# A change to a kernel

A Trainium2 kernel in Tile for eight cores. Each change is traced through the code before it is run; then its result is given, and at the end why.

## The inputs

From the reference program:

~~~python
D_MODEL = 1024
BATCH = 1
SEQ = 2048
DEPTH = 1
CTX_LEN = 256
GRID_W = 64
D_INNER = 2 * D_MODEL
W_POOL = D_INNER // 2
W_SSD = D_INNER - W_POOL
POOL_WINDOWS = (2, 4, 8, 16)
N_POOL_GROUPS = len(POOL_WINDOWS)
POOL_GROUP_W = W_POOL // N_POOL_GROUPS
SSD_HEADDIM = 64
SSD_HEADS = W_SSD // SSD_HEADDIM
SSD_GROUPS = 4
SSD_HEADS_PER_GROUP = SSD_HEADS // SSD_GROUPS
D_STATE = 128
D_CONV = 4
CONV_LEFT = D_CONV // 2
CHUNK = 128
N_DIR = 2
GN = SSD_GROUPS * D_STATE
CONV_DIM = W_SSD + 2 * GN
OFF_POOL_Z = W_POOL
OFF_SSD_Z = 2 * W_POOL
OFF_XBC = 2 * W_POOL + W_SSD
OFF_DT = OFF_XBC + CONV_DIM
PROJ_DIM = OFF_DT + N_DIR * SSD_HEADS
EPS = 1e-6
kernel_name = "hybrid_pool_ssd_prefix_dit_block"
_first_inputs = setup_float32
_narrow_inputs = setup_float32
~~~

The reference program's inputs, by name, type and shape, before any split over the cores:

~~~text
x: bfloat16 [1, 2048, 1024]
c: bfloat16 [1, 1024]
ctx: bfloat16 [1, 256, 1024]
c_ctx: bfloat16 [1024]
norm_w: bfloat16 [1, 1024]
w_ada: bfloat16 [1, 1024, 3072]
b_ada: bfloat16 [1, 3072]
w_in: bfloat16 [1, 1024, 5152]
conv_w: bfloat16 [1, 4, 2048]
conv_b: bfloat16 [1, 2048]
a_log: bfloat16 [1, 2, 16]
dt_bias: bfloat16 [1, 2, 16]
d_skip: bfloat16 [1, 16]
ssd_norm_w: bfloat16 [1, 1024]
pool_w: bfloat16 [1, 4, 256, 256]
pool_scale: bfloat16 [1, 1024]
w_out: bfloat16 [1, 2048, 1024]
final_norm_w: bfloat16 [1024]
~~~

## The kernel

This version passes the check below. Parts that the changes do not touch are left out, as marked.

~~~python
import ml_dtypes
import numpy as np
from concourse import bass, mybir
BF = mybir.dt.bfloat16
F32 = mybir.dt.float32
AF = mybir.ActivationFunctionType
OP = mybir.AluOpType
G8 = [list(range(8))]
ALL = ("core_a", "core_b", "hbm")
GRP = ("core_a", "core_b")
EPS = 1e-6
def input_shard_spec():
    return {
        "ctx": (None, ALL, None),
        "w_ada": (None, None, ALL),
        "b_ada": (None, ALL),
        "a_log": (None, None, GRP),
        "dt_bias": (None, None, GRP),
        "d_skip": (None, GRP),
        "pool_w": (None, GRP, None, "hbm"),
        "pool_scale": (None, ALL),
    }
def _tables():
    i = np.arange(128)
    ident = np.eye(128)
# ... lines 26 to 28 left out
    cf = np.concatenate([ident, uf, ub], 1).astype(np.float32)
    def box(n, w):
        m = np.zeros((n, n))
        for t in range(n):
            lo, hi = max(t - w // 2, 0), min(t + w - w // 2, n)
            m[lo:hi, t] = 1.0 / (hi - lo)
        return m
# ... lines 36 to 46 left out
def kernel(tc, ins, outs):
    nc = tc.nc
    out = outs[0]
    V, S, P, T = nc.vector, nc.scalar, nc.gpsimd, nc.tensor
    cb_np, cf_np, pool_np, hm_np = _tables()
    cb_d = nc.inline_tensor(cb_np, name="cb_table")
    cf_d = nc.inline_tensor(cf_np, name="cf_table")
    pool_d = nc.inline_tensor(pool_np, name="pool_table")
    half_d = nc.inline_tensor(hm_np, name="half_table")
    pid = nc.partition_id()
    g = pid // 2
    half = pid % 2
# ... lines 59 to 62 left out
    with contextlib.ExitStack() as es:
        big = es.enter_context(tc.tile_pool(name="big", bufs=1))
        sb = es.enter_context(tc.tile_pool(name="sb", bufs=1))
        dr = es.enter_context(tc.tile_pool(name="dr", bufs=1, space=bass.MemoryType.DRAM))
        ps = es.enter_context(tc.tile_pool(name="ps", bufs=1, space=bass.MemoryType.PSUM))
        def mm_ps(name="mm"):
            return ps.tile([128, 512], F32, name=name, tag="mm", bufs=4)
        def tr_ps(name="tr", dt=BF, n=1024):
            return ps.tile([128, n], dt, name=name, tag="tr", bufs=2)
        def sm_ps(name="sm"):
            return ps.tile([128, 512], F32, name=name, tag="sm", bufs=2)
        xc = big.tile([32, 1024], BF, name="xc", offset=130144)
        nc.sync.dma_start(out=xc[:], in_=ins["ctx"][0])
        rows1 = big.tile([27, 128], BF, name="rows1", offset=147552)
        S.dma_start(out=rows1[0:8, :], in_=ins["c"][0].rearrange("(k p) -> k p", p=128))
        S.dma_start(out=rows1[8:16, :], in_=ins["c_ctx"][:].rearrange("(k p) -> k p", p=128))
        S.dma_start(out=rows1[16:24, :], in_=ins["norm_w"][0].rearrange("(k p) -> k p", p=128))
        S.dma_start(out=rows1[24:27, :], in_=ins["b_ada"][0].rearrange("(k p) -> k p", p=128))
        cb = sb.tile([128, 384], BF, name="cb")
        nc.sync.dma_start(out=cb[:], in_=cb_d[:])
        xi = [big.tile([128, 1024], BF, name=f"xi{q}", offset=52800 + 2048 * q) for q in range(2)]
        for q in range(2):
            nc.sync.dma_start(out=xi[q][:], in_=x_in[0, bass.ds(pid * 128 + q * 1024, 128), :])
        wada = big.tile([128, 8, 384], BF, name="wada", offset=124000)
        nc.sync.dma_start(out=wada[:], in_=ins["w_ada"][0].rearrange("(k p) c -> p k c", p=128))
        warm = sb.tile([1, 8], F32, name="warm")
        V.memset(warm[:], 0.0)
        S.activation(warm[:], warm[:], AF.Silu)
        ident = cb[:, 0:128]
        cf = big.tile([128, 384], F32, name="cf", offset=144480)
        wu = big.tile([128, 8, 256], BF, name="wu", offset=115808)
        wraw = big.tile([128, 8, 904], BF, name="wraw", offset=66560)
        w_k = w_in[0].rearrange("(k p) c -> p k c", p=128)
        wdt32 = big.tile([128, 8, 32], BF, name="wdt32", offset=147040)
        nc.sync.dma_start(out=wraw[:, :, 264:520], in_=w_k[:, :, bass.ds(g * 256 + 3072, 256)])
        nc.sync.dma_start(out=wraw[:, :, 520:648], in_=w_k[:, :, bass.ds(g * 128 + 4096, 128)])
        nc.sync.dma_start(out=wdt32[:], in_=w_k[:, :, 5120:5152])
        nc.sync.dma_start(out=wraw[:, :, 8:264], in_=w_k[:, :, bass.ds(g * 256 + 2048, 256)])
        rows2 = big.tile([21, 128], BF, name="rows2", offset=147808)
        cw = ins["conv_w"][0]
        cbias = ins["conv_b"][0]
        nc.sync.dma_start(
            out=rows2[0:8, :], in_=cw[:, bass.ds(g * 256, 256)].rearrange("k (j p) -> k j p", p=128)
        )
        nc.sync.dma_start(out=rows2[8:12, :], in_=cw[:, bass.ds(g * 128 + 1024, 128)])
        nc.sync.dma_start(out=rows2[12:16, :], in_=cw[:, bass.ds(g * 128 + 1536, 128)])
        nc.sync.dma_start(
            out=rows2[16:18, :], in_=cbias[bass.ds(g * 256, 256)].rearrange("(j p) -> j p", p=128)
        )
        nc.sync.dma_start(
            out=rows2[18:19, :], in_=cbias[bass.ds(g * 128 + 1024, 128)].rearrange("(j p) -> j p", p=128)
        )
        nc.sync.dma_start(
            out=rows2[19:20, :], in_=cbias[bass.ds(g * 128 + 1536, 128)].rearrange("(j p) -> j p", p=128)
        )
        nc.sync.dma_start(out=rows2[20:21, :], in_=ins["pool_scale"][:])
        nwr = sb.tile([128, 256], BF, name="nwr")
        nc.sync.dma_start(
            out=nwr[:], in_=ins["ssd_norm_w"][0, bass.ds(g * 256, 256)].partition_broadcast(128)
        )
        cbr = sb.tile([1, 256], BF, name="cbr")
        nc.sync.dma_start(out=cbr[:], in_=cbias[bass.ds(g * 256, 256)].rearrange("(j p) -> j p", j=1))
        nc.sync.dma_start(out=wraw[:, :, 648:776], in_=w_k[:, :, bass.ds(g * 128 + 4608, 128)])
        dtb_in = sb.tile([1, 8], BF, name="dtb_in")
        nc.sync.dma_start(out=dtb_in[:], in_=ins["dt_bias"][:].rearrange("a d h -> a (d h)"))
        al_in = sb.tile([128, 8], BF, name="al_in")
        nc.sync.dma_start(out=al_in[:], in_=ins["a_log"][:].rearrange("a d h -> (a d h)").partition_broadcast(128))
        dsk_in = sb.tile([128, 4], BF, name="dsk_in")
        nc.sync.dma_start(out=dsk_in[:], in_=ins["d_skip"][0].partition_broadcast(128))
        hmask = sb.tile([128, 2], F32, name="hmask")
        nc.sync.dma_start(out=hmask[:], in_=half_d[bass.ds(half * 128, 128), :])
        nc.sync.dma_start(out=cf[:], in_=cf_d[:])
        nc.sync.dma_start(out=wu[:], in_=w_k[:, :, bass.ds(g * 256, 256)])
        wlin = big.tile([128, 2, 128], BF, name="wlin", offset=146528)
        nc.sync.dma_start(out=wlin[:], in_=ins["pool_w"][0, 0].rearrange("(k p) c -> p k c", p=128))
        nc.sync.dma_start(out=wraw[:, :, 776:904], in_=w_k[:, :, bass.ds(pid * 128 + 1024, 128)])
        ptab = sb.tile([128, 384], BF, name="ptab")
        nc.sync.dma_start(out=ptab[:], in_=pool_d[bass.ds(g * 128, 128), :])
        ones_f = big.tile([128, 128], F32, name="ones_f", offset=146016)
        P.memset(ones_f[:], 1.0)
        ones_b = sb.tile([128, 128], BF, name="ones_b")
        P.memset(ones_b[:], 1.0)
        t1 = tr_ps("t1")
        T.transpose(t1[:, 0:27], rows1[:], ident[0:27, 0:27])
        cols1 = sb.tile([128, 27], F32, name="cols1")
        V.tensor_copy(cols1[:], t1[:, 0:27])
        silc = sb.tile([128, 2, 8], BF, name="silc")
# ... lines 150 to 160 left out
        modo = sb.tile([128, 3, 2], F32, name="modo")
# ... lines 162 to 167 left out
        hms = big.tile([128, 9, 8, 132], BF, name="hms", offset=33792)
        hcT = big.tile([128, 8, 32], BF, name="hcT", offset=65088)
        junk = [big.tile([128, 1024], BF, name=f"junk{q}", offset=o) for q, o in ((0, 63040), (1, 140384))]
        xn = [big.tile([128, 1024], BF, name=f"xn{q}", offset=56896 + 2048 * q) for q in range(3)]
        ss = [sb.tile([128, 1], F32, name=f"ss{q}") for q in range(3)]
        rs = [sb.tile([128, 1], F32, name=f"rs{q}") for q in range(3)]
        def rsqrt(dst, x, n=2):
            np_, w = x.shape[0], x.shape[1]
            uid[0] += 1
            hx = sb.tile([128, w], F32, name=f"rq_h{uid[0]}", tag=f"rq_h{w}", bufs=2)
            y = sb.tile([128, w], F32, name=f"rq_y{uid[0]}", tag=f"rq_y{w}", bufs=2)
            t = sb.tile([128, w], F32, name=f"rq_t{uid[0]}", tag=f"rq_t{w}", bufs=2)
# ... lines 180 to 183 left out
            for i in range(n):
# ... lines 185 to 189 left out
                V.scalar_tensor_tensor(dst if i == n - 1 else y, t, 1.5, y, OP.add, OP.mult)
        def norm_rows(src, dst, np_, j):
            if j == 0:
                V.scalar_tensor_tensor(
                    junk[1][0:np_, :], src, 1.0 / 1024.0, src, OP.mult, OP.mult, accum_out=ss[j][0:np_, :]
                )
            else:
                S.activation(junk[0][0:np_, :], src, AF.Square, scale=1.0 / 32.0, accum_out=ss[j][0:np_, :])
            V.tensor_scalar(ss[j][0:np_, :], ss[j][0:np_, :], EPS, None, OP.add)
            rsqrt(rs[j][0:np_, :], ss[j][0:np_, :])
            V.tensor_scalar(dst, src, rs[j][0:np_, :], None, OP.mult)
# ... lines 201 to 226 left out
        modv = sb.tile([128, 24, 2], F32, name="modv")
        hmA = big.tile([128, 8, 8, 132], BF, name="hmA", offset=0)
        hmB = big.tile([128, 8, 8, 132], BF, name="hmB", offset=16896)
        hmc = big.tile([128, 8, 8, 32], BF, name="hmc", offset=132192)
        with tc.collective(
            replica_groups=G8, shared_outs=[modv[:], hmA[:], hmB[:], hmc[:]], sems=4, stream="in"
        ) as cc:
            i0 = cc.remote_dma_broadcast_einops(
                modv[:].rearrange("p (r m) c -> p r (m c)", r=8),
                modo[:].rearrange("p m c -> p (m c)"),
                remote_sem=cc.sems[0],
# ... lines 238 to 245 left out
            i2 = cc.remote_dma_broadcast_einops(
                hmA[:].rearrange("p r k t -> p r (k t)"),
                hf[:, 0:8, :],
                remote_sem=cc.sems[2],
                rearrange="R p S f -> S p R f",
            )
            i3 = cc.remote_dma_broadcast_einops(
                hmB[:].rearrange("p r k t -> p r (k t)"),
                hf[:, 1:9, :],
                remote_sem=cc.sems[3],
                rearrange="R p S f -> S p R f",
            )
            cc.wait_inc(cc.sems[0], i0, acquire=[modv[:]])
            cc.wait_inc(cc.sems[1], i1, acquire=[hmc[:]])
            cc.wait_inc(cc.sems[2], i2, acquire=[hmA[:]])
            cc.wait_inc(cc.sems[3], i3, acquire=[hmB[:]])
        t2 = tr_ps("t2")
        T.transpose(t2[:, 0:21], rows2[:], ident[0:21, 0:21])
        cols2 = sb.tile([128, 21], F32, name="cols2")
        V.tensor_copy(cols2[:], t2[:, 0:21])
        diag = big.tile([128, 16, 128], BF, name="diag", offset=97248)
        dcol = [[k * 2 for k in range(4)], [k * 2 + 1 for k in range(4)], [8, 9, 10, 11], [12, 13, 14, 15]]
        for ti in range(4):
            for k in range(4):
                j = dcol[ti][k]
                P.tensor_scalar(diag[:, ti * 4 + k, :], ident, cols2[:, j : j + 1], None, OP.mult)
        cbcol = [cols2[:, 16 + ti : 17 + ti] for ti in range(4)]
        diagd = sb.tile([128, 4, 128], BF, name="diagd")
        dsk = sb.tile([128, 4], F32, name="dsk")
        V.tensor_copy(dsk[:], dsk_in[:])
        for h in range(4):
            P.tensor_scalar(diagd[:, h, :], ident, dsk[:, h : h + 1], None, OP.mult)
        a8 = sb.tile([128, 8], F32, name="a8")
        sh_b = sb.tile([128, 8, 2], BF, name="sh_b")
        V.tensor_copy(sh_b[:], modv[:, 0:8, :])
        A = sb.tile([128, 2, 8], F32, name="A")
        for c_ in range(2):
            V.scalar_tensor_tensor(A[:, c_, :], modv[:, 8:16, c_], 1.0, cols1[:, 16:24], OP.add, OP.mult)
        V.tensor_copy(
            wraw[:, :, 0:8].rearrange("p k (d h) -> p k d h", d=2),
            wdt32[:].rearrange("p k (d h) -> p k d h", d=2)[:, :, :, bass.ds(g * 4, 4)],
        )
        wctx = big.tile([128, 8, 384], BF, name="wctx", offset=81024)
        wdtc = big.tile([128, 8, 8], BF, name="wdtc", offset=148064)
        wlat = big.tile([128, 8, 904], BF, name="wlat", offset=101344)
        V.tensor_tensor(
            wdtc[:], wraw[:, :, 0:8], A[:, 1, :].unsqueeze(2).broadcast_to([128, 8, 8]), OP.mult
        )
        for k in range(8):
            S.activation(wctx[:, k, :], wraw[:, k, 264:648], AF.Copy, scale=A[:, 1, k : k + 1])
        for k in range(8):
            V.tensor_scalar(wlat[:, k, 0:264], wraw[:, k, 0:264], A[:, 0, k : k + 1], None, OP.mult)
        for k in range(8):
            V.tensor_scalar(wlat[:, k, 264:776], wraw[:, k, 264:776], A[:, 0, k : k + 1], None, OP.mult)
        bcol_ps = sm_ps("bcol_ps")
        ccols = [264, 392, 520, 648, 776]
# ... lines 302 to 310 left out
        bcol = sb.tile([128, 5, 2], F32, name="bcol")
# ... lines 312 to 322 left out
        brow_zs = sb.tile([1, 264], BF, name="brow_zs")
        V.memset(brow_zs[:, 0:8], 0.0)
        V.tensor_copy(brow_zs[:, 8:264], brow_ps[0:1, 16:272])
        dtrow = sb.tile([1, 2, 8], F32, name="dtrow")
        V.tensor_tensor(
            dtrow[:],
            brow_ps[0:1, 0:16].rearrange("p (c m) -> p c m", c=2),
            dtb_in[:].unsqueeze(1).broadcast_to([1, 2, 8]),
            OP.add,
        )
        dtb_ps = sm_ps("dtb_ps")
        T.matmul(dtb_ps[:, 0:16], ones_f[0:1, :], dtrow[:].rearrange("p c m -> p (c m)"), start=True, stop=True)
        dtb = sb.tile([128, 2, 8], F32, name="dtb")
        V.tensor_copy(dtb[:], dtb_ps[:, 0:16])
        for k in range(8):
            V.tensor_scalar(wlat[:, k, 776:904], wraw[:, k, 776:904], A[:, 0, k : k + 1], None, OP.mult)
        hal = sb.tile([128, 8, 4], BF, name="hal")
        P.tensor_copy(hal[:, :, 0:2], hmA[:, 7, :, 128:130])
        P.tensor_copy(hal[:, :, 2:3], hmA[:, 0, :, 130:131])
        hmn = big.tile([128, 8, 256], BF, name="hmn", offset=136288)
        V.tensor_copy(hmn[:].rearrange("p k (r t) -> p r k t", r=8), hmc[:])
        uT = [big.tile([128, 1027], BF, name=f"uT{t}", offset=87296 + 2080 * t) for t in range(4)]
        uTc = [big.tile([128, 259], BF, name=f"uTc{t}", offset=95616 + 544 * t) for t in range(3)]
        for t in range(3):
            P.memset(uTc[t][:, 0:2], 0.0)
            P.memset(uTc[t][:, 258:259], 0.0)
            pc = mm_ps("pc")
            for k in range(8):
                T.matmul(
# ... lines 352 to 356 left out
                )
            V.tensor_scalar(uTc[t][:, 2:258], pc[:, 0:256], bcol[:, t, 1:2], None, OP.add)
        dtv = sb.tile([128, 10, 8], F32, name="dtv")
        zs = sb.tile([128, 8, 256], BF, name="zs")
        for i in range(10):
            pz = mm_ps("pz")
            for k in range(8):
                if i < 2:
                    T.matmul(
                        pz[:, 0:8], hmn[:, k, i * 128 : i * 128 + 128], wdtc[:, k, :], start=(k == 0), stop=(k == 7)
                    )
                else:
                    T.matmul(
                        pz[:, 0:264], hmA[:, i - 2, k, 0:128], wlat[:, k, 0:264], start=(k == 0), stop=False
                    )
            if i >= 2:
# ... lines 373 to 376 left out
        dta = sb.tile([128, 10, 8], F32, name="dta")
        e_ = sb.tile([128, 10, 8], F32, name="e_")
        lg = sb.tile([128, 10, 8], F32, name="lg")
        po = sb.tile([128, 10, 8], F32, name="po")
        mk = sb.tile([128, 10, 8], mybir.dt.uint32, name="mk")
        dt = sb.tile([128, 10, 8], F32, name="dt")
        adt = sb.tile([128, 10, 8], F32, name="adt")
# ... lines 384 to 401 left out
        ac = sb.tile([128, 20, 8], F32, name="ac")
        V.tensor_copy(ac[:], ac_ps[:, 0:160])
        tot = ac[:, 10:20, :]
        dcy = sb.tile([128, 10, 8], F32, name="dcy")
        S.activation(dcy[:], tot, AF.Exp)
        tmp = sb.tile([128, 10, 8], F32, name="tmp")
        wst = sb.tile([128, 10, 8], F32, name="wst")
        V.tensor_tensor(tmp[:], tot, ac[:, 0:10, :], OP.subtract)
        V.tensor_scalar(tmp[:], tmp[:], 0.0, None, OP.min)
        S.activation(wst[:], tmp[:], AF.Exp)
        V.tensor_tensor(wst[:], wst[:], dt[:], OP.mult)
        tots = sb.tile([128, 8, 8], F32, name="tots")
        V.tensor_copy(tots[:, :, 0:4], tot[:, 9:1:-1, 0:4])
        V.tensor_copy(tots[:, :, 4:8], tot[:, 2:10, 4:8])
        aft = sb.tile([128, 9, 8], F32, name="aft")
        V.memset(aft[:, 0, :], 0.0)
        for i in range(8):
            V.tensor_tensor(aft[:, i + 1, :], aft[:, i, :], tots[:, i, :], OP.add)
        S.activation(aft[:], aft[:], AF.Exp)
        wend = sb.tile([128, 8, 8], F32, name="wend")
        V.tensor_tensor(wend[:, :, 0:4], aft[:, 7::-1, 0:4], wst[:, 2:10, 0:4], OP.mult)
        V.tensor_tensor(wend[:, :, 4:8], aft[:, 0:8, 4:8], wst[:, 2:10, 4:8], OP.mult)
        lnd = sb.tile([128, 8, 8], F32, name="lnd")
        acl = sb.tile([128, 8, 8], F32, name="acl")
        V.tensor_scalar(lnd[:], dt[:, 2:10, :], 1e-38, None, OP.max)
        S.activation(lnd[:], lnd[:], AF.Ln)
        V.tensor_tensor(acl[:], ac[:, 2:10, :], lnd[:], OP.subtract)
        acT_ps = ps.tile([128, 512], F32, name="acT_ps", tag="sm", bufs=2)
        T.transpose(acT_ps[0:64, 0:128], ac[:, 2:10, :].rearrange("p c m -> p (c m)"), cf[:, 0:128])
        acT = sb.tile([64, 128], F32, name="acT")
        V.tensor_copy(acT[:], acT_ps[0:64, 0:128])
        ac_d = dr.tile([64, 128], F32, name="ac_d")
        nc.sync.dma_start(out=ac_d[:], in_=acT[:])
        wo = big.tile([128, 16, 1024], BF, name="wo", offset=33792)
        wo_d = ins["w_out"][0].rearrange("(k p) c -> p k c", p=128)
        for j in range(8):
            nc.sync.dma_start(out=wo[:, j * 2 : j * 2 + 2, :], in_=wo_d[:, j * 2 : j * 2 + 2, :])
        grow = sb.tile([128, 1024], BF, name="grow")
        for kk in range(2):
            gp = mm_ps("gp")
            for k in range(4):
                dg = sb.tile([128, 128], BF, name="dg", tag="dg", bufs=2)
                P.tensor_scalar(dg[:], ident, modv[:, 16 + kk * 4 + k, 0:1], None, OP.mult)
                T.matmul(gp[:, k * 128 : k * 128 + 128], ones_b[:], dg[:], start=True, stop=True)
            S.copy(grow[:, kk * 512 : kk * 512 + 512], gp[:])
        for j in range(16):
            P.tensor_tensor(wo[:, j, :], wo[:, j, :], grow[:], OP.mult)
        for q in range(2):
            for t in range(4):
                pl = mm_ps("pl")
                for k in range(8):
                    T.matmul(
                        pl[:],
                        wlat[:, k, ccols[t] : ccols[t] + 128],
                        hmA[:, 4 * q : 4 * q + 4, k, 0:128],
                        start=(k == 0),
                        stop=(k == 7),
                    )
                if t < 3:
                    V.tensor_scalar(
                        uT[t][:, 2 + 512 * q : 514 + 512 * q], pl[:], bcol[:, t, 0:1], None, OP.add
                    )
                else:
                    S.activation(
                        uT[t][:, 2 + 512 * q : 514 + 512 * q], pl[:], AF.Identity, bias=bcol[:, t, 0:1]
                    )
        ph = sm_ps("ph")
        for t in range(4):
# ... lines 470 to 477 left out
            V.tensor_scalar(
                uT[t][:, 0:2], ph[:, t * 4 : t * 4 + 2], bcol[:, t, 0:1], hmask[:, 0:1], OP.add, OP.mult
            )
            V.tensor_scalar(
                uT[t][:, 1026:1027], ph[:, t * 4 + 2 : t * 4 + 3], bcol[:, t, 0:1], hmask[:, 1:2], OP.add, OP.mult
            )
        sc_o = [66560 + 4096 * i for i in range(5)] + [124000, 128096, 164960]
        SC = [big.tile([128, 2, 8, 128], BF, name=f"SC{i}", offset=sc_o[i]) for i in range(8)]
        for i in range(8):
            AR = big.tile([128, 8, 128], F32, name=f"AR{i}", offset=132192 + 4096 * (i % 2))
            nc.sync.dma_start(
                out=AR[:].rearrange("p m l -> p (m l)"),
                in_=ac_d[i * 8 : i * 8 + 8, :].rearrange("m l -> (m l)").partition_broadcast(128),
            )
            seg = big.tile([128, 8, 128], F32, name=f"seg{i}", offset=(140384, 148576)[i % 2])
            for m in range(8):
                V.tensor_scalar(
                    seg[:, m, :], AR[:, m, :], acl[:, i, m : m + 1], lnd[:, i, m : m + 1], OP.subtract, OP.min
                )
            S.activation(SC[i][:, 0], seg[:], AF.Exp)
            S.activation(SC[i][:, 1], AR[:], AF.Exp)
        wuT = big.tile([128, 2, 1024], BF, name="wuT", offset=119904)
        for cc_ in range(2):
            tw = tr_ps(f"tw{cc_}")
            for k in range(8):
                T.transpose(
                    tw[:, k * 128 : k * 128 + 128], wu[:, k, cc_ * 128 : cc_ * 128 + 128], ident
                )
            S.copy(wuT[:, cc_, :], tw[:])
        wul = big.tile([128, 8, 128], BF, name="wul", offset=160864)
        for kk in range(2):
            wp = mm_ps("wp")
            for k in range(4):
                for cc_ in range(2):
                    T.matmul(
                        wp[:, k * 128 : k * 128 + 128],
                        wuT[:, cc_, (kk * 4 + k) * 128 : (kk * 4 + k) * 128 + 128],
                        wlin[:, cc_, :],
                        start=(cc_ == 0),
                        stop=(cc_ == 1),
                    )
            V.tensor_tensor(
                wul[:, kk * 4 : kk * 4 + 4, :],
                wp[:].rearrange("p (k c) -> p k c", k=4),
                A[:, 0, kk * 4 : kk * 4 + 4].unsqueeze(2).broadcast_to([128, 4, 128]),
                OP.mult,
            )
        vA = big.tile([128, 16, 128], BF, name="vA", offset=115808)
        for b in range(4):
            src, r0 = (hmA if b < 2 else hmB), (b % 2) * 4
            pv = mm_ps("pva")
            for j in range(4):
                for k in range(8):
                    T.matmul(
                        pv[:, j * 128 : j * 128 + 128],
                        src[:, r0 + j, k, 0:128],
                        wul[:, k, :],
                        start=(k == 0),
                        stop=(k == 7),
                    )
            S.copy(vA[:, b * 4 : b * 4 + 4, :], pv[:])
        BT = sb.tile([128, 10, 128], BF, name="BT")
        CT = sb.tile([128, 8, 128], BF, name="CT")
        xt = sb.tile([128, 10, 256], BF, name="xt")
        Bt = sb.tile([128, 10, 128], BF, name="Bt")
        def conv_ch(t, src, o, n, dst):
            pv = mm_ps("pv")
            for k in range(4):
                T.matmul(pv[:, 0:n], diag[:, t * 4 + k, :], src[:, o + k : o + k + n], start=(k == 0), stop=(k == 3))
            S.activation(dst, pv[:, 0:n], AF.Silu, bias=cbcol[t])
        def conv_tok(src, o, i):
            pv = mm_ps("pvt")
            for t in range(2):
                for k in range(4):
                    T.matmul(
                        pv[:, t * 128 : t * 128 + 128],
                        src[t][:, o + k : o + k + 128],
                        diag[:, t * 4 + k, :],
                        start=(k == 0),
                        stop=False,
                    )
                T.matmul(
                    pv[:, t * 128 : t * 128 + 128],
                    ones_b[0:1, :],
                    cbr[:, t * 128 : t * 128 + 128],
                    start=False,
                    stop=True,
# ... lines 565 to 574 left out
        for j in range(2):
# ... lines 576 to 578 left out
            V.tensor_copy(Bt[:, j * 5 : j * 5 + 5, :], tb[:, 0:640])
        def weigh(eng, dst, i, w):
            eng.tensor_tensor(
                dst.rearrange("p (d h c) -> p d h c", d=2, h=4),
                xt[:, i, :].rearrange("p (h c) -> p h c", h=4).unsqueeze(1).broadcast_to([128, 2, 4, 64]),
                w.rearrange("p (d h) -> p d h", d=2).unsqueeze(3).broadcast_to([128, 2, 4, 64]),
                OP.mult,
            )
        xw = [
            big.tile([128, 512], BF, name=f"xw{i}", offset=(119904 + 1024 * i if i < 2 else 152672 + 1024 * (i - 2)))
# ... lines 589 to 592 left out
        hctx = sb.tile([128, 512], F32, name="hctx")
        def bcast8(ap):
            return ap.unsqueeze(2).broadcast_to([128, 8, 64])
        def v8(ap):
            return ap.rearrange("p (m c) -> p m c", m=8)
        for s_ in range(2):
# ... lines 599 to 603 left out
            else:
                dcx = sb.tile([128, 8], F32, name="dcx")
# ... lines 606 to 609 left out
        wsel = sb.tile([128, 8, 4], F32, name="wsel")
        asel = sb.tile([128, 4], F32, name="asel")
        V.tensor_copy(wsel[:], wend[:, :, bass.ds(half * 4, 4)])
        V.tensor_copy(asel[:], aft[:, 8, bass.ds(half * 4, 4)])
        zend = mm_ps("zend")
        for i in range(8):
            xe = big.tile([128, 256], BF, name=f"xe{i}", offset=162912 + 512 * (i % 2))
            V.tensor_tensor(
                xe[:].rearrange("p (h c) -> p h c", h=4),
                xt[:, 2 + i, :].rearrange("p (h c) -> p h c", h=4),
                wsel[:, i, :].unsqueeze(2).broadcast_to([128, 4, 64]),
                OP.mult,
            )
            T.matmul(zend[:, 0:256], Bt[:, 2 + i, :], xe[:], start=(i == 0), stop=(i == 7))
        htmp = sb.tile([128, 512], F32, name="htmp")
        esel = sb.tile([128, 256], BF, name="esel")
        V.tensor_tensor(
            htmp[:, 0:256].rearrange("p (h c) -> p h c", h=4),
            hctx[:, bass.ds(half * 256, 256)].rearrange("p (h c) -> p h c", h=4),
            asel[:].unsqueeze(2).broadcast_to([128, 4, 64]),
            OP.mult,
        )
        V.tensor_tensor(esel[:], htmp[:, 0:256], zend[:, 0:256], OP.add)
        ercv = big.tile([128, 8, 256], BF, name="ercv", offset=119904)
        with tc.collective(replica_groups=G8, shared_outs=[ercv[:]], sems=1, stream="st") as cc:
            inc = cc.remote_dma_broadcast_einops(
                ercv[:], esel[:], remote_sem=cc.sems[0], repeat="R p f -> S p R f"
            )
            cc.wait_inc(cc.sems[0], inc, acquire=[ercv[:]])
        zp = sb.tile([128, 2048], BF, name="zp")
        def nat(a, n):
            return half * (2 * n) + n * a if a < 2 else (1 - half) * (2 * n) + n * (a - 2)
        for a in range(4):
            src = hmA if a < 2 else hmB
            pz = mm_ps("pzp")
            for k in range(8):
                T.matmul(
                    pz[:],
                    wlat[:, k, 776:904],
                    src[:, 4 * (a % 2) : 4 * (a % 2) + 4, k, 0:128],
                    start=(k == 0),
                    stop=(k == 7),
                )
            S.activation(zp[:, bass.ds(nat(a, 512), 512)], pz[:], AF.Silu, bias=bcol[:, 4, 0:1])
        for i in range(8):
            gps = sm_ps("gps")
            T.matmul(gps[:, 0:128], BT[:, 2 + i, :], CT[:, i, :], start=True, stop=True)
            Gm = big.tile([128, 2, 128], BF, name=f"Gm{i}", offset=163936 + 512 * (i % 2))
            V.tensor_tensor(
                Gm[:],
                gps[:, 0:128].unsqueeze(1).broadcast_to([128, 2, 128]),
                cb[:, 128:384].rearrange("p (d l) -> p d l", d=2),
                OP.mult,
            )
            sv = SC[i][:, 0].rearrange("p (d h) l -> p d h l", d=2)
            V.tensor_tensor(sv, sv, Gm[:].unsqueeze(2).broadcast_to([128, 2, 4, 128]), OP.mult)
            V.tensor_tensor(
                SC[i][:, 1], SC[i][:, 1], CT[:, i : i + 1, :].broadcast_to([128, 8, 128]), OP.mult
            )
        hcur = sb.tile([128, 512], F32, name="hcur")
        V.tensor_copy(hcur[:], hctx[:])
        oth = g * 2 + 1 - half
        V.tensor_copy(
            hcur[:].rearrange("p (d c) -> p d c", d=2)[:, bass.ds(1 - half, 1), :],
            ercv[:, bass.ds(oth, 1), :],
        )
        dcp = sb.tile([128, 8, 8], F32, name="dcp")
        V.tensor_copy(dcp[:, :, 0:4], dcy[:, 2:10, 0:4])
        V.tensor_copy(dcp[:, :, 4:8], dcy[:, 9:1:-1, 4:8])
        hb = big.tile([128, 8, 512], BF, name="hb", offset=144480)
# ... lines 680 to 686 left out
            T.matmul(pst[:, 256:512], Bt[:, 9 - s_, :], xw[9 - s_][:, 256:512], start=True, stop=True)
            V.tensor_tensor(v8(htmp[:]), v8(hcur[:]), bcast8(dcp[:, s_, :]), OP.mult)
            V.tensor_tensor(hcur[:], htmp[:], pst[:], OP.add)
        rb = big.tile([128, 64, 32], BF, name="rb", offset=0)
        nv = big.tile([128, 64, 32], BF, name="nv", offset=4096)
        tB = big.tile([128, 16, 128], BF, name="tB", offset=8192)
        psnd = big.tile([128, 2, 8, 128], BF, name="psnd", offset=16896)
        prcv = big.tile([128, 2, 8, 128], BF, name="prcv", offset=20992)
        def pool_branch():
            for b in range(4):
                for half_, dst in ((0, rb), (1, nv)):
                    pr = mm_ps("pr")
                    for j in range(4):
                        T.matmul(
                            pr[:, j * 128 : j * 128 + 128],
                            vA[:, b * 4 + j, :],
                            ptab[:, half_ * 128 : half_ * 128 + 128],
                            start=True,
                            stop=True,
                        )
                    o = dst[:, :, bass.ds(nat(b, 8), 8)].rearrange("p c r -> p r c")
                    i_ = pr[:].rearrange("p (r c) -> p r c", r=8)
                    if half_ == 0:
                        V.tensor_copy(o, i_)
                    else:
                        S.copy(o, i_)
            for b8 in range(2):
                tb = tr_ps("tbp")
                for b in range(8):
                    c0 = (b8 * 8 + b) * 4
# ... lines 717 to 753 left out
        xo = [big.tile([128, 1024], BF, name=f"xo{q}", offset=25088 + 2048 * q) for q in range(2)]
# ... lines 755 to 760 left out
        fw = big.tile([128, 1024], BF, name="fw", offset=29184)
        nc.sync.dma_start(out=fw[:], in_=ins["final_norm_w"][:].partition_broadcast(128))
        def ssd_chunk(i, snd):
            py = sm_ps("py")
# ... lines 765 to 772 left out
            gt = sb.tile([128, 256], BF, name="gt", tag="gt", bufs=2)
            V.tensor_tensor(gt[:], py[:, 0:256], zs[:, i, :], OP.mult)
            jg = sb.tile([128, 256], BF, name="jg")
            gs = sb.tile([128, 2], F32, name="gs", tag="gs", bufs=2)
# ... lines 777 to 787 left out
            )
        def out_pool(q):
            po_ = [mm_ps("po") for _ in range(2)]
            for n in range(2):
                T.matmul(po_[n][:], ident, xo[q][:, n * 512 : n * 512 + 512], start=True, stop=False)
                for r in range(8):
                    T.matmul(po_[n][:], prcv[:, q, r, :], wo[:, r, n * 512 : n * 512 + 512], start=False, stop=False)
            return po_
        def finish(q, rcv, po_):
            jk = big.tile([128, 1024], BF, name=f"jk{q}", offset=140384)
            ot = big.tile([128, 1024], BF, name=f"ot{q}", offset=(142432, 138336)[q])
# ... lines 799 to 809 left out
            fs = sb.tile([128, 2], F32, name=f"fs{q}")
            fr = sb.tile([128, 2], F32, name=f"fr{q}")
# ... lines 812 to 826 left out
            og = big.tile([128, 8, 1024], BF, name=f"og{q}", offset=(66560, 144480)[q])
# ... lines 828 to 835 left out
        for q in range(2):
            snd = big.tile([128, 2, 8, 64], BF, name=f"snd{q}", offset=12288 + 2048 * q)
            rcv = big.tile([128, 2, 8, 64], BF, name=f"rcv{q}", offset=160864 + 2048 * q)
# ... lines 839 to 849 left out
~~~

## The check

Each version is built for the chip and then run in the instruction-level simulator with its race detector on. The run must end, and the outputs must be finite and agree with the reference within bounds. A version can fail by a data race, a semaphore race, a deadlock, NaN or inf, wrong values, a read of memory that it has not written, or a refusal by the build. The simulator fills memory that was never written with NaN and refuses most reads of bytes that still belong to an earlier tile. Tile gives a tile its slot at its first write; tiles of one tag take their slots in the order in which the code first writes them, while other ready work may be reordered; a deadlock over slots is found when the kernel is built.

## Change 1, to the kernel above

~~~diff
--- before.py
+++ after.py
@@ -92,6 +92,15 @@
         cf = big.tile([128, 384], F32, name="cf", offset=144480)
         wu = big.tile([128, 8, 256], BF, name="wu", offset=115808)
         wraw = big.tile([128, 8, 904], BF, name="wraw", offset=66560)
+        dtb_in = sb.tile([1, 8], BF, name="dtb_in")
+        nc.sync.dma_start(out=dtb_in[:], in_=ins["dt_bias"][:].rearrange("a d h -> a (d h)"))
+        al_in = sb.tile([128, 8], BF, name="al_in")
+        nc.sync.dma_start(out=al_in[:], in_=ins["a_log"][:].rearrange("a d h -> (a d h)").partition_broadcast(128))
+        dsk_in = sb.tile([128, 4], BF, name="dsk_in")
+        nc.sync.dma_start(out=dsk_in[:], in_=ins["d_skip"][0].partition_broadcast(128))
+        hmask = sb.tile([128, 2], F32, name="hmask")
+        nc.sync.dma_start(out=hmask[:], in_=half_d[bass.ds(half * 128, 128), :])
+        nc.sync.dma_start(out=cf[:], in_=cf_d[:])
         w_k = w_in[0].rearrange("(k p) c -> p k c", p=128)
         wdt32 = big.tile([128, 8, 32], BF, name="wdt32", offset=147040)
         nc.sync.dma_start(out=wraw[:, :, 264:520], in_=w_k[:, :, bass.ds(g * 256 + 3072, 256)])
@@ -101,37 +110,28 @@
         rows2 = big.tile([21, 128], BF, name="rows2", offset=147808)
         cw = ins["conv_w"][0]
         cbias = ins["conv_b"][0]
-        nc.sync.dma_start(
+        P.dma_start(
             out=rows2[0:8, :], in_=cw[:, bass.ds(g * 256, 256)].rearrange("k (j p) -> k j p", p=128)
         )
-        nc.sync.dma_start(out=rows2[8:12, :], in_=cw[:, bass.ds(g * 128 + 1024, 128)])
-        nc.sync.dma_start(out=rows2[12:16, :], in_=cw[:, bass.ds(g * 128 + 1536, 128)])
-        nc.sync.dma_start(
+        P.dma_start(out=rows2[8:12, :], in_=cw[:, bass.ds(g * 128 + 1024, 128)])
+        P.dma_start(out=rows2[12:16, :], in_=cw[:, bass.ds(g * 128 + 1536, 128)])
+        P.dma_start(
             out=rows2[16:18, :], in_=cbias[bass.ds(g * 256, 256)].rearrange("(j p) -> j p", p=128)
         )
-        nc.sync.dma_start(
+        P.dma_start(
             out=rows2[18:19, :], in_=cbias[bass.ds(g * 128 + 1024, 128)].rearrange("(j p) -> j p", p=128)
         )
-        nc.sync.dma_start(
+        P.dma_start(
             out=rows2[19:20, :], in_=cbias[bass.ds(g * 128 + 1536, 128)].rearrange("(j p) -> j p", p=128)
         )
-        nc.sync.dma_start(out=rows2[20:21, :], in_=ins["pool_scale"][:])
+        P.dma_start(out=rows2[20:21, :], in_=ins["pool_scale"][:])
         nwr = sb.tile([128, 256], BF, name="nwr")
-        nc.sync.dma_start(
+        P.dma_start(
             out=nwr[:], in_=ins["ssd_norm_w"][0, bass.ds(g * 256, 256)].partition_broadcast(128)
         )
         cbr = sb.tile([1, 256], BF, name="cbr")
-        nc.sync.dma_start(out=cbr[:], in_=cbias[bass.ds(g * 256, 256)].rearrange("(j p) -> j p", j=1))
+        P.dma_start(out=cbr[:], in_=cbias[bass.ds(g * 256, 256)].rearrange("(j p) -> j p", j=1))
         nc.sync.dma_start(out=wraw[:, :, 648:776], in_=w_k[:, :, bass.ds(g * 128 + 4608, 128)])
-        dtb_in = sb.tile([1, 8], BF, name="dtb_in")
-        nc.sync.dma_start(out=dtb_in[:], in_=ins["dt_bias"][:].rearrange("a d h -> a (d h)"))
-        al_in = sb.tile([128, 8], BF, name="al_in")
-        nc.sync.dma_start(out=al_in[:], in_=ins["a_log"][:].rearrange("a d h -> (a d h)").partition_broadcast(128))
-        dsk_in = sb.tile([128, 4], BF, name="dsk_in")
-        nc.sync.dma_start(out=dsk_in[:], in_=ins["d_skip"][0].partition_broadcast(128))
-        hmask = sb.tile([128, 2], F32, name="hmask")
-        nc.sync.dma_start(out=hmask[:], in_=half_d[bass.ds(half * 128, 128), :])
-        nc.sync.dma_start(out=cf[:], in_=cf_d[:])
         nc.sync.dma_start(out=wu[:], in_=w_k[:, :, bass.ds(g * 256, 256)])
         wlin = big.tile([128, 2, 128], BF, name="wlin", offset=146528)
         nc.sync.dma_start(out=wlin[:], in_=ins["pool_w"][0, 0].rearrange("(k p) c -> p k c", p=128))
@@ -259,23 +259,6 @@
             cc.wait_inc(cc.sems[1], i1, acquire=[hmc[:]])
             cc.wait_inc(cc.sems[2], i2, acquire=[hmA[:]])
             cc.wait_inc(cc.sems[3], i3, acquire=[hmB[:]])
-        t2 = tr_ps("t2")
-        T.transpose(t2[:, 0:21], rows2[:], ident[0:21, 0:21])
-        cols2 = sb.tile([128, 21], F32, name="cols2")
-        V.tensor_copy(cols2[:], t2[:, 0:21])
-        diag = big.tile([128, 16, 128], BF, name="diag", offset=97248)
-        dcol = [[k * 2 for k in range(4)], [k * 2 + 1 for k in range(4)], [8, 9, 10, 11], [12, 13, 14, 15]]
-        for ti in range(4):
-            for k in range(4):
-                j = dcol[ti][k]
-                P.tensor_scalar(diag[:, ti * 4 + k, :], ident, cols2[:, j : j + 1], None, OP.mult)
-        cbcol = [cols2[:, 16 + ti : 17 + ti] for ti in range(4)]
-        diagd = sb.tile([128, 4, 128], BF, name="diagd")
-        dsk = sb.tile([128, 4], F32, name="dsk")
-        V.tensor_copy(dsk[:], dsk_in[:])
-        for h in range(4):
-            P.tensor_scalar(diagd[:, h, :], ident, dsk[:, h : h + 1], None, OP.mult)
-        a8 = sb.tile([128, 8], F32, name="a8")
         sh_b = sb.tile([128, 8, 2], BF, name="sh_b")
         V.tensor_copy(sh_b[:], modv[:, 0:8, :])
         A = sb.tile([128, 2, 8], F32, name="A")
@@ -341,6 +324,23 @@
         P.tensor_copy(hal[:, :, 2:3], hmA[:, 0, :, 130:131])
         hmn = big.tile([128, 8, 256], BF, name="hmn", offset=136288)
         V.tensor_copy(hmn[:].rearrange("p k (r t) -> p r k t", r=8), hmc[:])
+        t2 = tr_ps("t2")
+        T.transpose(t2[:, 0:21], rows2[:], ident[0:21, 0:21])
+        cols2 = sb.tile([128, 21], F32, name="cols2")
+        V.tensor_copy(cols2[:], t2[:, 0:21])
+        diag = big.tile([128, 16, 128], BF, name="diag", offset=97248)
+        dcol = [[k * 2 for k in range(4)], [k * 2 + 1 for k in range(4)], [8, 9, 10, 11], [12, 13, 14, 15]]
+        for ti in range(4):
+            for k in range(4):
+                j = dcol[ti][k]
+                V.tensor_scalar(diag[:, ti * 4 + k, :], ident, cols2[:, j : j + 1], None, OP.mult)
+        cbcol = [cols2[:, 16 + ti : 17 + ti] for ti in range(4)]
+        diagd = sb.tile([128, 4, 128], BF, name="diagd")
+        dsk = sb.tile([128, 4], F32, name="dsk")
+        V.tensor_copy(dsk[:], dsk_in[:])
+        for h in range(4):
+            V.tensor_scalar(diagd[:, h, :], ident, dsk[:, h : h + 1], None, OP.mult)
+        a8 = sb.tile([128, 8], F32, name="a8")
         uT = [big.tile([128, 1027], BF, name=f"uT{t}", offset=87296 + 2080 * t) for t in range(4)]
         uTc = [big.tile([128, 259], BF, name=f"uTc{t}", offset=95616 + 544 * t) for t in range(3)]
         for t in range(3):
@@ -430,6 +430,10 @@
         T.transpose(acT_ps[0:64, 0:128], ac[:, 2:10, :].rearrange("p c m -> p (c m)"), cf[:, 0:128])
         acT = sb.tile([64, 128], F32, name="acT")
         V.tensor_copy(acT[:], acT_ps[0:64, 0:128])
+        eaT = big.tile([64, 128], BF, name="eaT", offset=148192)
+        S.activation(eaT[:], acT[:], AF.Exp)
+        ea_d = dr.tile([64, 128], BF, name="ea_d")
+        nc.sync.dma_start(out=ea_d[:], in_=eaT[:])
         ac_d = dr.tile([64, 128], F32, name="ac_d")
         nc.sync.dma_start(out=ac_d[:], in_=acT[:])
         wo = big.tile([128, 16, 1024], BF, name="wo", offset=33792)
@@ -441,10 +445,10 @@
             gp = mm_ps("gp")
             for k in range(4):
                 dg = sb.tile([128, 128], BF, name="dg", tag="dg", bufs=2)
-                P.tensor_scalar(dg[:], ident, modv[:, 16 + kk * 4 + k, 0:1], None, OP.mult)
+                V.tensor_scalar(dg[:], ident, modv[:, 16 + kk * 4 + k, 0:1], None, OP.mult)
                 T.matmul(gp[:, k * 128 : k * 128 + 128], ones_b[:], dg[:], start=True, stop=True)
             S.copy(grow[:, kk * 512 : kk * 512 + 512], gp[:])
-        for j in range(16):
+        for j in range(10):
             P.tensor_tensor(wo[:, j, :], wo[:, j, :], grow[:], OP.mult)
         for q in range(2):
             for t in range(4):
@@ -483,59 +487,24 @@
             )
         sc_o = [66560 + 4096 * i for i in range(5)] + [124000, 128096, 164960]
         SC = [big.tile([128, 2, 8, 128], BF, name=f"SC{i}", offset=sc_o[i]) for i in range(8)]
-        for i in range(8):
+        def decay(i):
             AR = big.tile([128, 8, 128], F32, name=f"AR{i}", offset=132192 + 4096 * (i % 2))
             nc.sync.dma_start(
                 out=AR[:].rearrange("p m l -> p (m l)"),
                 in_=ac_d[i * 8 : i * 8 + 8, :].rearrange("m l -> (m l)").partition_broadcast(128),
             )
-            seg = big.tile([128, 8, 128], F32, name=f"seg{i}", offset=(140384, 148576)[i % 2])
+            nc.sync.dma_start(
+                out=SC[i][:, 1].rearrange("p m l -> p (m l)"),
+                in_=ea_d[i * 8 : i * 8 + 8, :].rearrange("m l -> (m l)").partition_broadcast(128),
+            )
+            seg = big.tile([128, 8, 128], F32, name=f"seg{i}", offset=((140384, 148576) if i < 2 else (87296, 91392))[i % 2])
             for m in range(8):
                 V.tensor_scalar(
                     seg[:, m, :], AR[:, m, :], acl[:, i, m : m + 1], lnd[:, i, m : m + 1], OP.subtract, OP.min
                 )
             S.activation(SC[i][:, 0], seg[:], AF.Exp)
-            S.activation(SC[i][:, 1], AR[:], AF.Exp)
-        wuT = big.tile([128, 2, 1024], BF, name="wuT", offset=119904)
-        for cc_ in range(2):
-            tw = tr_ps(f"tw{cc_}")
-            for k in range(8):
-                T.transpose(
-                    tw[:, k * 128 : k * 128 + 128], wu[:, k, cc_ * 128 : cc_ * 128 + 128], ident
-                )
-            S.copy(wuT[:, cc_, :], tw[:])
-        wul = big.tile([128, 8, 128], BF, name="wul", offset=160864)
-        for kk in range(2):
-            wp = mm_ps("wp")
-            for k in range(4):
-                for cc_ in range(2):
-                    T.matmul(
-                        wp[:, k * 128 : k * 128 + 128],
-                        wuT[:, cc_, (kk * 4 + k) * 128 : (kk * 4 + k) * 128 + 128],
-                        wlin[:, cc_, :],
-                        start=(cc_ == 0),
-                        stop=(cc_ == 1),
-                    )
-            V.tensor_tensor(
-                wul[:, kk * 4 : kk * 4 + 4, :],
-                wp[:].rearrange("p (k c) -> p k c", k=4),
-                A[:, 0, kk * 4 : kk * 4 + 4].unsqueeze(2).broadcast_to([128, 4, 128]),
-                OP.mult,
-            )
-        vA = big.tile([128, 16, 128], BF, name="vA", offset=115808)
-        for b in range(4):
-            src, r0 = (hmA if b < 2 else hmB), (b % 2) * 4
-            pv = mm_ps("pva")
-            for j in range(4):
-                for k in range(8):
-                    T.matmul(
-                        pv[:, j * 128 : j * 128 + 128],
-                        src[:, r0 + j, k, 0:128],
-                        wul[:, k, :],
-                        start=(k == 0),
-                        stop=(k == 7),
-                    )
-            S.copy(vA[:, b * 4 : b * 4 + 4, :], pv[:])
+        for i in range(2):
+            decay(i)
         BT = sb.tile([128, 10, 128], BF, name="BT")
         CT = sb.tile([128, 8, 128], BF, name="CT")
         xt = sb.tile([128, 10, 256], BF, name="xt")
@@ -636,6 +605,8 @@
                 ercv[:], esel[:], remote_sem=cc.sems[0], repeat="R p f -> S p R f"
             )
             cc.wait_inc(cc.sems[0], inc, acquire=[ercv[:]])
+        for j in range(10, 16):
+            P.tensor_tensor(wo[:, j, :], wo[:, j, :], grow[:], OP.mult)
         zp = sb.tile([128, 2048], BF, name="zp")
         def nat(a, n):
             return half * (2 * n) + n * a if a < 2 else (1 - half) * (2 * n) + n * (a - 2)
@@ -651,7 +622,49 @@
                     stop=(k == 7),
                 )
             S.activation(zp[:, bass.ds(nat(a, 512), 512)], pz[:], AF.Silu, bias=bcol[:, 4, 0:1])
-        for i in range(8):
+        wuT = big.tile([128, 2, 1024], BF, name="wuT", offset=119904)
+        for cc_ in range(2):
+            tw = tr_ps(f"tw{cc_}")
+            for k in range(8):
+                T.transpose(
+                    tw[:, k * 128 : k * 128 + 128], wu[:, k, cc_ * 128 : cc_ * 128 + 128], ident
+                )
+            S.copy(wuT[:, cc_, :], tw[:])
+        wul = big.tile([128, 8, 128], BF, name="wul", offset=160864)
+        for kk in range(2):
+            wp = mm_ps("wp")
+            for k in range(4):
+                for cc_ in range(2):
+                    T.matmul(
+                        wp[:, k * 128 : k * 128 + 128],
+                        wuT[:, cc_, (kk * 4 + k) * 128 : (kk * 4 + k) * 128 + 128],
+                        wlin[:, cc_, :],
+                        start=(cc_ == 0),
+                        stop=(cc_ == 1),
+                    )
+            V.tensor_tensor(
+                wul[:, kk * 4 : kk * 4 + 4, :],
+                wp[:].rearrange("p (k c) -> p k c", k=4),
+                A[:, 0, kk * 4 : kk * 4 + 4].unsqueeze(2).broadcast_to([128, 4, 128]),
+                OP.mult,
+            )
+        vA = big.tile([128, 16, 128], BF, name="vA", offset=115808)
+        for b in range(4):
+            src, r0 = (hmA if b < 2 else hmB), (b % 2) * 4
+            pv = mm_ps("pva")
+            for j in range(4):
+                for k in range(8):
+                    T.matmul(
+                        pv[:, j * 128 : j * 128 + 128],
+                        src[:, r0 + j, k, 0:128],
+                        wul[:, k, :],
+                        start=(k == 0),
+                        stop=(k == 7),
+                    )
+            S.copy(vA[:, b * 4 : b * 4 + 4, :], pv[:])
+        for i in range(2, 5):
+            decay(i)
+        def masked(i):
             gps = sm_ps("gps")
             T.matmul(gps[:, 0:128], BT[:, 2 + i, :], CT[:, i, :], start=True, stop=True)
             Gm = big.tile([128, 2, 128], BF, name=f"Gm{i}", offset=163936 + 512 * (i % 2))
@@ -666,6 +679,8 @@
             V.tensor_tensor(
                 SC[i][:, 1], SC[i][:, 1], CT[:, i : i + 1, :].broadcast_to([128, 8, 128]), OP.mult
             )
+        for i in range(5):
+            masked(i)
         hcur = sb.tile([128, 512], F32, name="hcur")
         V.tensor_copy(hcur[:], hctx[:])
         oth = g * 2 + 1 - half
@@ -687,6 +702,9 @@
             T.matmul(pst[:, 256:512], Bt[:, 9 - s_, :], xw[9 - s_][:, 256:512], start=True, stop=True)
             V.tensor_tensor(v8(htmp[:]), v8(hcur[:]), bcast8(dcp[:, s_, :]), OP.mult)
             V.tensor_tensor(hcur[:], htmp[:], pst[:], OP.add)
+        for i in range(5, 8):
+            decay(i)
+            masked(i)
         rb = big.tile([128, 64, 32], BF, name="rb", offset=0)
         nv = big.tile([128, 64, 32], BF, name="nv", offset=4096)
         tB = big.tile([128, 16, 128], BF, name="tB", offset=8192)
~~~

### Trace

1. Hunks in order.
 - Input loads: `dtb_in`, `al_in`, `dsk_in`, `hmask` and `cf` load earlier on sync. `rows2`, `nwr` and `cbr` load through `P.dma_start`.
 - `t2`, `cols2`, `diag`, `dsk`, `diagd` and `a8` move from after the first collective to after `hmn`. Diagonal multiplies go from P to V.
 - New `eaT` [64,128] BF at 148192, and DRAM tile `ea_d`.
 - `dg` moves to V. The `wo` scaling splits into j 0..9 and 10..15.
 - `decay(i)`: `SC[i][:,1]` now comes by DMA from `ea_d`; `seg` for i>=2 sits at 87296/91392. Calls are 0..1, 2..4, 5..7.
 - `wuT`, `wul`, `vA` move behind the `zp` loop, so behind the `ercv` collective.
 - `masked(i)`: 0..4 before `hcur`, 5..7 after the state loop.

2. Early loads. `cf` covers 144480..146016, and the printed early neighbours `junk1` (140384..142432) and `ones_f` (146016) miss it. `half` is defined before `hmask` is loaded. The Trainium skill's DMA page makes transpose the HWDGE-only form; these are plain copies with BF at both ends, so GpSimd may issue them. All seven `rows2` pieces (0:8, 8:12, 12:16, 16:18, 18:19, 19:20, 20:21) are still written, 21 rows in all, and the transpose of `rows2[:]` is an ordinary tracked read. Closed.

3. Moved diagonals. Does a reader of `cols2`, `diag`, `dsk` or `a8` lie between the old and new places? The printed lines there use `cols1`, `A`, `modv`, `wraw` and the bias rows. Lines 302-310 and 312-322 are left out and are not judged. `diag` is 16*128*2 = 4096 bytes, 97248..101344: `uTc2` ends at 96704+518 = 97222 and `wlat` starts at 101344. First printed use is `conv_ch`, later. VectorE with an SBUF `[128,1]` scalar is legal. Closed for what is printed.

4. `eaT`. 256 bytes at 148192..148448. `wdtc` is 148064..148192 and `seg1` starts at 148576, so it fits the gap; `hb` (144480..152672) comes later and overlaps it in order. Contents: `acT` row c*8+m is chunk c, column m. `ea_d[i*8 : i*8+8]` flattened as (m l) is the layout that `AR` uses, 1024 values, BF to BF, so no cast. The old line was `S.activation(SC[i][:, 1], AR[:], AF.Exp)`; the same exponent of the same float32 value is now rounded to BF before broadcasting. Values agree. `eaT` is written from `acT` after its copy, and `ea_d` is written before its reads. Closed.

5. `dg` and `wo`. `dg` has two buffers, eight trips, each written then read by one matmul; the engine changes only. For `wo`, j=0..9 plus j=10..15 is sixteen, each scaled once before `out_pool` reads r=0..7. Nothing printed overwrites `grow` in between. Closed.

6. `seg` and `SC`, run by hand.
 - i=0: AR 132192, seg 140384..144480. i=1: AR 136288, seg 148576..152672. Same as before.
 - i=2: seg 87296..91392 over `uT0` (87296..89350) and `uT1` (89376..91430). i=3: 91392..95488 over `uT1`, `uT2`, `uT3` (ending 95590); `uTc0` at 95616 is clear. The convolutions that consume `uT` are written before the decay(2) call, so the tiles can be released.
 - i=4 is the last before `hcur`; SC4 ends at 87040, below 87296.
 - i=5..7: SC5 124000, SC6 128096..132192, SC7 164960. AR7 136288..140384 sits ahead of `ot1` at 138336, which comes later.
 - Each `masked(i)` follows its `decay(i)`, and the DMA into `SC[i][:,1]` precedes the in-place multiply by `CT`. Closed.

7. Delayed reads. `wu` (115808..119904) is now read behind `zp`: xw0/xw1 start at 119904, SC5 at 124000, so nothing printed takes its bytes before `vA`. `wlin` (146528..147040) survives: seg0 ends at 144480, seg1 starts at 148576, and `hb` comes later. hmA/hmB are read by `vA` before `rb` at 0 and `psnd` at 16896 are written. `wul` (160864..162912) lies between xw9's end at 160864 and `xe` at 162912.

8. `wuT` against `ercv`. `ercv` is 8*256*2 = 4096 bytes at 119904..124000; `wuT` is 2*1024*2 = 4096 at the same place. `ercv` is read by `ercv[:, bass.ds(oth, 1), :]`, written after the `wuT` copies. Is the received state overwritten?
 Tile gives the place at the first write, and a release depends on all accessors of the old tile. If `ercv` holds the bytes, `S.copy(wuT[:, cc_, :], tw[:])` must wait for the `hcur` copy. That copy needs only `hctx` and `ercv`, neither made from `wuT`. So no overwrite follows; the question becomes a cycle.

9. Cycle, with `ercv` first. tw0 and tw1 hold both `tr` slots; `wp`, `wul`, `vA` and later `mm` tiles wait. The `hcur` copies need V alone, no PSUM slot. They are ready work and may go ahead of the V multiply for `wul`. Then `ercv` is released, `wuT` is written, `wp` runs, `wlin` is released and `hb` can be written. masked(0..4) needs `sm` slots and SC, not `wuT`. The chain ends.

10. Cycle, with `wuT` first. `wuT` could become ready before `esel`. Then `ercv` waits for `wul`, which waits for `wp`. In `mm` order `wp` stands behind `zend` and four `pzp`; `zend` is freed by `esel`, and the `pzp` tiles by S. None needs `ercv` to have arrived, so this order ends too. Taking the bytes even before xw0 would be worse, since the context products are presumably written ahead of `wp`; that loop is partly left out. Against it, `tw0` stands behind both `tb` tiles in `tr` order, and those follow the conversions that make xw0 and xw1 ready. The remaining risk is schedule-dependent and not shown.

11. Remote writes. Peers write `ercv` under the `st` collective with `shared_outs=[ercv[:]]` and `acquire=[ercv[:]]`, both unchanged; the wait on `cc.sems[0]` still precedes the read. No semaphore is added by hand. Closed.

12. Weighing. Bytes, shapes, values and engines all close on printed lines. The riskiest new access is `wuT` at `offset=119904` while `ercv` still has its read ahead; it closes because `ercv[:, bass.ds(oth, 1), :]` does not depend on `wuT` and can be issued first. Should that not hold in the builder, a deadlock over slots is the likely failure. The forecast is that the change passes.

Verdict before the run: it passes the check (chance of passing: 66 in 100).

### Result

The version passed the check.

## Why change 1 passed

A near version deadlocked:

~~~text
concourse.bass_interp.DeadlockException: Deadlock detected!
Tile AR7_1517 (needed by I-1518, InstDMACopy from kernel.py::492) is waiting for a slot of tag 'offset=136288 bytes=4096 bufs=1 align_bytes=32' of pool 'big' (bufs=1); all of that tag's slots are held by AR5_1479.
Tile seg5_1482 (needed by I-1483, InstTensorScalarPtr from kernel.py::502) is waiting for a slot of tag 'offset=148576 bytes=4096 bufs=1 align_bytes=32' of pool 'big' (bufs=1); live tiles on the bytes of that tag's free slots: hb_1427.
[cut]
~~~

From that version to this one:

~~~diff
--- before.py
+++ after.py
@@ -498,5 +498,5 @@
                 in_=ea_d[i * 8 : i * 8 + 8, :].rearrange("m l -> (m l)").partition_broadcast(128),
             )
-            seg = big.tile([128, 8, 128], F32, name=f"seg{i}", offset=(140384, 148576)[i % 2])
+            seg = big.tile([128, 8, 128], F32, name=f"seg{i}", offset=((140384, 148576) if i < 2 else (87296, 91392))[i % 2])
             for m in range(8):
                 V.tensor_scalar(
~~~

The easiest place to break was where `seg5` and `seg7` sit. `hb` takes 144480..152672 (8*512*2 = 8192 bytes) and is declared just before the state loop, where left-out lines presumably write it first, ahead of the `decay(i)` calls for 5..7. At 148576 an odd `seg` would cover 148576..152672, the upper half of `hb`. The line that keeps it right is the `seg` offset `((140384, 148576) if i < 2 else (87296, 91392))[i % 2]`: `seg5` and `seg7` then cover 91392..95488, bytes of `uT1` to `uT3`, whose convolutions are written earlier.

The near version differs only in that line. Its message says `seg5_1482` waits on bytes of live `hb_1427`, and `AR7_1517` waits on `AR5_1479`. By the code, the `V.tensor_scalar` that reads `AR5` writes `seg5`, so `AR5` stays held while `seg5` has no place. The missing link, likely: `hb` is freed only after the last `ssd_chunk`, which needs `SC` tiles that `seg5` and `seg7` have yet to produce; those lines are left out and the message is cut.

The deciding rule comes from the code with the message: a tile cannot take bytes of a live tile whose release depends on that tile. The build found the near fault, so no program reached a chip.

The trace in hindsight. The forecast was right, but the deciding risk was only half closed. Step 6 placed `seg` for i=2..4 correctly over `uT` and checked SC5..7, yet never set the former odd offset 148576 against `hb`; steps 8 to 12 spent the weight on `wuT` and `ercv`.

Step 10 is false in "`ercv` waits for `wul`": the code writes `ercv` before `wuT`, and Tile keeps the first writes of overlapping offset tiles in program order, so `wuT` waits for the last use of `ercv` and never the reverse; also, the `wul` multiply reads `wp`, not `wuT`.

Step 10 also rests on left-out lines for the `tb` tiles, the context products and what makes xw0 and xw1 ready. The pass settles, for this build, the slot-cycle doubt of steps 8 to 10.

Step 12 is too strong in "Bytes, shapes, values and engines all close on printed lines": `seg5` and `seg7` were never compared with `hb`, and steps 3 and 10 themselves leave lines unjudged.

To carry over. When part of a loop that fills fixed-offset scratch tiles is moved behind the write of a longer-lived tile, compare each scratch range with that tile's range. Then ask whether the tile's release needs what the scratch produces.
